# A change to a kernel

A Trainium2 kernel in raw Bass. Each change is traced through the code before it is run; then its result is given, and at the end why.

## The inputs

From the reference program:

~~~python
D_MODEL = 1024
BATCH = 1
SEQ = 1024
DEPTH = 1
DEC_BATCH = 8
DEC_SEQ = 16
PAST_LEN = 512
CHUNK = 64
Q_BLOCK = 128
MIX_DIM = D_MODEL
SSD_WIDTH = MIX_DIM // 2
SSD_HEADDIM = 64
SSD_HEADS = SSD_WIDTH // SSD_HEADDIM
SSD_GROUPS = 2
SSD_HPG = SSD_HEADS // SSD_GROUPS
SSD_STATE = 128
SSD_CONV = 4
SSD_CHUNK = CHUNK
SSD_CONV_DIM = SSD_WIDTH + 2 * SSD_GROUPS * SSD_STATE
DA_WIDTH = MIX_DIM - SSD_WIDTH
DA_DK = 64
DA_DV = 2 * DA_DK
DA_HEADS = DA_WIDTH // DA_DV
REL_BUCKETS = 32
REL_MAX_DIST = 128
D_FF = ((8 * D_MODEL // 3 + 127) // 128) * 128
FFN_CONV = 3
EPS = 1e-6
IN_DIM = SSD_WIDTH + SSD_CONV_DIM + SSD_HEADS + 3 * DA_WIDTH
SPLITS = [SSD_WIDTH,
          SSD_WIDTH + SSD_CONV_DIM,
          SSD_WIDTH + SSD_CONV_DIM + SSD_HEADS,
          SSD_WIDTH + SSD_CONV_DIM + SSD_HEADS + DA_WIDTH,
          SSD_WIDTH + SSD_CONV_DIM + SSD_HEADS + 2 * DA_WIDTH]
kernel_name = 'hybrid_ssd_diffattn_streaming_encoder_step'
~~~

The reference program's inputs, by name, type and shape:

~~~text
x_prompt: float32 [1, 1024, 1024]
x_sample: float32 [8, 16, 1024]
c_prompt: float32 [1, 1024]
c_sample: float32 [8, 1024]
cache_k: float32 [1, 8, 512, 4, 128]
cache_v: float32 [1, 8, 512, 4, 128]
state_ssm: float32 [1, 8, 8, 64, 128]
state_ssm_conv: float32 [1, 8, 3, 1024]
state_ffn_conv: float32 [1, 8, 2, 5632]
w_ada: float32 [1, 1024, 6144]
b_ada: float32 [1, 6144]
norm_mix_w: float32 [1, 1024]
w_in: float32 [1, 1024, 3080]
ssm_conv_w: float32 [1, 4, 1024]
ssm_conv_b: float32 [1, 1024]
ssm_dt_bias: float32 [1, 8]
ssm_a_log: float32 [1, 8]
ssm_d: float32 [1, 8]
ssm_norm_w: float32 [1, 512]
lambda_q1: float32 [1, 64]
lambda_k1: float32 [1, 64]
lambda_q2: float32 [1, 64]
lambda_k2: float32 [1, 64]
attn_subln_w: float32 [1, 128]
rel_bias: float32 [32, 4]
w_out: float32 [1, 1024, 1024]
norm_ffn_w: float32 [1, 1024]
w_up: float32 [1, 1024, 5632]
ffn_conv_w: float32 [1, 3, 5632]
ffn_conv_b: float32 [1, 5632]
w_down: float32 [1, 2816, 1024]
final_norm_w: float32 [1024]
~~~

## The kernel

This version passes the check below. Parts that the changes do not touch are left out, as marked.

~~~python
from contextlib import ExitStack
import numpy as np
import concourse.bass as bass
from concourse import mybir
F32 = mybir.dt.float32
F32R = mybir.dt.float32r
ALU = mybir.AluOpType
ACT = mybir.ActivationFunctionType
AX = mybir.AxisListType
P = 128
D = 1024
KT = D // P
SEQ, NB, TS, PAST = 1024, 8, 16, 512
T = SEQ + NB * TS
NT = T // P
NPT = SEQ // P
HS, HP, HN = 8, 64, 128
NH, DK, DV = 4, 64, 128
DFF = 2816
FT = DFF // P
NCOND = 1 + NB
# ... lines 22 to 25 left out
TG = 384
NG = T // TG
XB_W = 3 + SEQ + NB * (TS + 3)
def constants():
# ... lines 30 to 57 left out
    at, cols = 0, {}
    for k, v in c.items():
        cols[k] = (at, at + v.shape[1])
        at += v.shape[1]
    return np.concatenate([np.asarray(v, np.float32) for v in c.values()], 1), cols, onehot[0:32].astype(np.float32)
def build(nc, a, o):
# ... lines 64 to 69 left out
    gates_d = dram("gates_scratch", (2, NCOND, D))
    bias_d = dram("bias_scratch", (NH, 384))
    x2_d = dram("x2_scratch", (T, D))
# ... lines 73 to 75 left out
    def at(name, shape, off, dt=F32):
        n = int(np.prod(shape[1:])) * 4
        assert off + n <= top, (name, off + n - top)
        return nc.alloc_sbuf_tensor_at(name, shape, dt, offset=off)
    def keep(name, shape, dt=F32):
        off = cursor[0]
        cursor[0] = off + (int(np.prod(shape[1:])) * 4 + 31) // 32 * 32
        return at(name, shape, off, dt)
    class Region:
        def __init__(self, off, end):
            self.off, self.end = off, end
        def __call__(self, name, shape, dt=F32):
            off = self.off
            self.off = off + (int(np.prod(shape[1:])) * 4 + 31) // 32 * 32
            assert self.off <= self.end, (name, self.off - self.end)
            return at(name, shape, off, dt)
# ... lines 92 to 95 left out
    WR = keep("weights_raw", [P, 3, D])
    WH = [keep(f"weights_hi{i}", [P, D], F32R) for i in range(3)]
    WL = [keep(f"weights_lo{i}", [P, D], F32R) for i in range(3)]
    xr_off = cursor[0]
    XR = keep("x_rows", [P, 2, D])
# ... lines 101 to 124 left out
    R2 = R1 + 2 * KT * T * 4
    R3 = R2 + KT * T * 4
    R4 = R3 + 4 * T * 4
    r = Region(R1, top)
    CROW = r("cond_rows", [NCOND, D])
    CROWS = r("cond_silu", [NCOND, D])
    VROW = r("vector_rows", [21, P])
    BROW = r("b_ada_rows", [48, P])
    SROW = r("ssm_conv_rows", [29, D])
# ... lines 134 to 140 left out
    HH = r("h_hi", [P, KT, T], F32R)
    HL = r("h_lo", [P, KT, T], F32R)
    XIN = at("x_T", [P, NT, KT, P], R2)
    XBC = at("xbc_T", [P, 8, T], R2)
    ZT = at("z_T", [P, 4, T], R3)
    r = Region(R3, R4)
    UA = [r(f"w_ada_unit{i}", [P, D]) for i in range(4)]
    MRL = r("mod_rows_late", [P, 512])
    GR = at("gate_rows", [NCOND, 2, D], xr_off)
    r = Region(R4, top)
    XRAW = r("conv_in", [P, 2, XB_W])
    CACC = r("conv_acc", [P, 2, T])
# ... lines 153 to 155 left out
    DTROW = r("dt_by_heads", [HS, T])
    CT = r("cond_T", [P, KT, 32])
    XSQ = at("x_squares_unread", [P, 3, D], R4)
    TAILR = at("ssm_tail_rows", [27, D], xr_off)
# ... lines 160 to 175 left out
    QT = r("q_T", [P, NH, T])
    KTT = r("k_T", [P, NH, T])
    r = Region(R4, top)
    VTOK = r("v_rows", [P, NT, 512])
    tmpa_off = r.off
    TMPA = r("kv_tmp_a", [P, T])
# ... lines 182 to 184 left out
    TMPB = at("kv_tmp_b", [P, T], xr_off)
# ... lines 186 to 190 left out
    PR = r("probs", [P, 2, 2, D])
    attn_off = r.off
    ATT = r("attn", [P, 2, D])
# ... lines 194 to 202 stand in the diff
    r = Region(attn_off, attn_off + 8192)
    PSS = [r(f"probs_s{i}", [P, 528]) for i in range(2)]
    CSEL = r("combine", [P, 2, 64])
# ... lines 206 to 211 left out
    YH = at("y_hi", [P, KT, T], R2, F32R)
    YL = at("y_lo", [P, KT, T], R1, F32R)
    r = Region(R4, top)
# ... lines 215 to 224 stand in the diff
    FH = r("h2_hi", [P, KT, NA], F32R)
    FL = r("h2_lo", [P, KT, NA], F32R)
    GT = r("g_T", [P, FT, NA])
# ... lines 228 to 231 left out
    ff = r.off
# ... lines 233 to 237 left out
    SQJ = at("squares_unread", [P, D], ff - 4 * TG * 4)
    YSQR = XR[:, 0, :]
# ... lines 240 to 246 left out
    YA = r("y_new", [P, 3, D])
    r = Region((top - 16384) // 32 * 32, top)
    N2 = r("x2_normed", [P, 2, D])
    N2R = [r("h2_raw", [P, 2, KT, P])]
    r = Region(KEEP_END, KEEP_END + 2 * KT * NA * 4)
    FNW = r("final_norm_rows", [P, D])
    FGS = r("gate_ffn_sample", [P, D])
    h2b = r.off
# ... lines 255 to 257 left out
    FG = r("gate_ffn", [P, D])
    YT_ = r("y_tmp2", [P, 2, 512])
    FROWS = at("ffn_tail_rows", [18, 2 * DFF], h2b)
    ctx = ExitStack()
    with ctx:
        PS = ctx.enter_context(nc.psum_tensor("PS", [P, 8, 512], F32))
        sems = {}
        def sem(name):
            if name not in sems:
                sems[name] = ctx.enter_context(nc.semaphore(name))
            return sems[name]
# ... lines 269 to 273 left out
        def mark(ins, name):
            count[name] = count.get(name, 0) + 1
            ins.then_inc(sem(name), 1)
# ... lines 277 to 351 left out
        x_all = [a["x_prompt"][0, j * P:(j + 1) * P, :] for j in range(NPT)] + \
# ... lines 353 to 366 left out
        def _(sp):
# ... lines 368 to 389 left out
            setup(HB[:, 0, :], a["ssm_dt_bias"].to_broadcast([P, HS]))
            setup(HB[:, 1, :], a["ssm_a_log"].to_broadcast([P, HS]))
            setup(HB[:, 2, :], a["ssm_d"].to_broadcast([P, HS]))
            for i, n in enumerate(("lambda_q1", "lambda_k1", "lambda_q2", "lambda_k2")):
                setup(LQK[:, i, :], a[n].to_broadcast([P, DK]))
            ada_in(2)
            ada_in(3)
            def pair_in(i):
                sp.wait_ge(sem("ada_used"), 4 + max(0, i - 1))
                c0 = LATE_SECTIONS[i // 4] * D
                for t in range(2):
                    k = 2 * (i % 4) + t
                    sp.dma_start(UA[2 * (i % 2) + t][:, :], a["w_ada"][0, k * P:(k + 1) * P, c0:c0 + D])\
# ... lines 403 to 417 left out
        def _(pe):
# ... lines 419 to 567 left out
            def ssd_in(j):
                cols = slice(j * P, (j + 1) * P)
# ... lines 570 to 593 left out
            def ssd_out(j):
                cols = slice(j * P, (j + 1) * P)
# ... lines 596 to 804 left out
            for g in range(3):
                for f in range(KT):
# ... lines 807 to 811 left out
                    if f < 4:
                        pe.wait_ge(*((sem("yz_lo"), 1) if g == 0 else (sem("yz_lo_late"), g)))
                    else:
                        pe.wait_ge(sem("yo_lo"), ((f - 4) * T + (g + 1) * TG - 1) // 512 + 1)
                    for jj in range(3):
                        for half in range(2):
                            if f == 0 and g >= 1:
                                pe.wait_ge(sem("mix_out"), 6 * (g - 1) + 2 * jj + half + 1)
# ... lines 820 to 838 left out
            pe.wait_ge(sem("mix_out"), 18)
# ... lines 840 to 850 left out
                    pe.wait_ge(sem("h_lo"), 3 * (g + 1))
# ... lines 852 to 867 left out
            for s, (kind, grp, i) in enumerate(MIXED):
# ... lines 869 to 872 left out
                        pe.wait_ge(sem("h_lo"), NT)
# ... lines 874 to 877 left out
                gg, f = divmod(i, FT)
# ... lines 879 to 882 left out
                for jj in range(3):
                    for half in range(2):
                        if f == 0 and gg >= 1:
                            pe.wait_ge(sem("down_out"), 6 * (gg - 1) + 2 * jj + half + 1)
# ... lines 887 to 909 left out
        def _(ve):
# ... lines 911 to 964 left out
            def norm_tiles(n0, tiles, A, sh, nbuf, raw, banks, part=None):
                def raw_tile(jj):
                    for half in range(2):
                        ve.wait_ge(sem("h_turned"), 2 * (n0 + jj) + half + 1)
                        if jj >= 2 and half == 0:
                            ve.wait_ge(sem("h_lo"), n0 + jj - 1)
# ... lines 971 to 982 left out
                        else:
                            for k in range(4):
# ... lines 985 to 987 left out
                                shf = SCOL[:, sh, k0 + k, 1:NCOND].unsqueeze(2).to_broadcast([P, NB, TS])
# ... lines 989 to 994 left out
                for jj in range(first, end):
                    ve.wait_ge(sem("h_sd"), n0 + jj + 1)
                    ch(ve.reciprocal(STAT[:, 16 + jj:17 + jj], STAT[:, jj:jj + 1]))
                    out(ve.tensor_scalar(nbuf[:, jj % 2, :], XR[:, jj % 2, :], STAT[:, 16 + jj:17 + jj], None, ALU.mult),
# ... lines 999 to 1008 left out
            def late_out(s):
# ... lines 1010 to 1014 left out
                else:
                    out(ve.tensor_tensor(SCOL[:, s, :, :], PS[:, 6, 0:KT * NCOND].rearrange("p (k c) -> p k c", k=KT),
                                         BCOL[:, 8 * s + 8:8 * s + 16].unsqueeze(2).to_broadcast([P, KT, NCOND]),
                                         ALU.add), "ada_sum_out")
            for g in range(NG):
                if g == 2:
                    x4 = XIN[:, NPT, :, :].rearrange("p k (b t) -> p k b t", b=NB)
                    ch(ve.tensor_tensor(x4, x4, AM[:, :, 1:NCOND].unsqueeze(3).to_broadcast([P, KT, NB, TS]), ALU.mult))
                    out(ve.tensor_tensor(x4, x4, SCOL[:, 0, :, 1:NCOND].unsqueeze(3).to_broadcast([P, KT, NB, TS]), ALU.add),
# ... lines 1024 to 1030 left out
            out(ve.tensor_tensor(WDTL[:, :, :], WDT[:, :, :], WDTH[:, :, :].bitcast(F32), ALU.subtract), "wdt_split")
            for c in range(8):
                X = XRAW[:, c % 2, :]
                smp = X[:, 3 + SEQ:XB_W].rearrange("p (b t) -> p b t", b=NB)
                if c >= 2:
                    again(ve, "tails")
                mark(ve.memset(X[:, 0:3], 0.0), "dve_step")
# ... lines 1038 to 1042 left out
                As = A[:, SEQ:T].rearrange("p (b t) -> p b t", b=NB)
                for t in range(4):
                    w = SSMC[:, c, t:t + 1]
                    pi, si = X[:, t:t + SEQ], smp[:, :, t:t + TS]
# ... lines 1047 to 1058 left out
                mark(ve.tensor_copy(TAIL[:, c, 0:3], X[:, SEQ:SEQ + 3]), "dve_step")
# ... lines 1060 to 1068 left out
            ch(ve.tensor_tensor(DT[:, :, :], PS[:, 7, 0:NT * HS].rearrange("p (j h) -> p j h", j=NT),
                                HB[:, 0, :].unsqueeze(1).to_broadcast([P, NT, HS]), ALU.add))
# ... lines 1071 to 1076 left out
            ch(ve.scalar_tensor_tensor(out=DTA[:, :, :], in0=DT[:, :, :], scalar=-1.0,
                                       in1=HB[:, 3, :].unsqueeze(1).to_broadcast([P, NT, HS]),
                                       op0=ALU.mult, op1=ALU.mult))
            out(ve.tensor_copy(XD2[0][:, :].rearrange("p (h n) -> p h n", h=HS),
                               DTA[:, NPT, :].unsqueeze(2).to_broadcast([P, HS, HP])), "dve_once")
            ch(ve.tensor_tensor(LAM[:, 2:3], LAM[:, 1:2], LAM[:, 0:1], ALU.subtract))
# ... lines 1083 to 1093 left out
            def ssd_tile_in(j):
# ... lines 1095 to 1099 left out
                for h in range(HS):
                    ins = ve.tensor_scalar(seg[:, h, :], PS[:, 3 + h // 4, (h % 4) * P:(h % 4 + 1) * P],
                                           SM[:, j * 16 + h:j * 16 + h + 1], 0.0, ALU.subtract, ALU.min)
                    mark(ins, "dve_step" if h < HS - 1 else "seg")
                xs = heads(PS[:, 0, :])
                mark(ve.tensor_tensor(heads(XD[:, :]), xs, DT[:, j, :].unsqueeze(2).to_broadcast([P, HS, HP]), ALU.mult),
                     "xd")
                mark(ve.tensor_tensor(heads(YX[:, :]), xs, HB[:, 2, :].unsqueeze(2).to_broadcast([P, HS, HP]), ALU.mult),
# ... lines 1108 to 1111 left out
                for g in range(2):
                    ins = ve.tensor_tensor(s4[:, g, :, :], s4[:, g, :, :],
                                           CBM[:, g, :].unsqueeze(1).to_broadcast([P, 4, P]), ALU.mult)
                    mark(ins, "dve_step" if g == 0 else "ssd_m")
                again(ve, "ssd_read")
            def ssd_tile_out(j):
# ... lines 1118 to 1120 left out
                if j >= 1:
                    mark(ve.tensor_tensor(heads(Y2[:, :]), heads(PS[:, 6, :]),
                                          ESM[:, j * 16:j * 16 + 8].unsqueeze(2).to_broadcast([P, HS, HP]), ALU.mult),
                         "dve_step")
                if 1 <= j < NPT:
                    ve.wait_ge(sem("cd_exp"), j + 1)
                    mark(ve.tensor_tensor(heads(HT[:, :]), heads(HT[:, :]),
                                          CD[:, j % 2, :].unsqueeze(2).to_broadcast([P, HS, HP]), ALU.mult), "dve_step")
# ... lines 1129 to 1138 left out
                out(ve.tensor_tensor(ZT[:, :, j * P:(j + 1) * P], YX[:, :].rearrange("p (k n) -> p k n", k=4),
                                     ZT[:, :, j * P:(j + 1) * P], ALU.mult), "ssd_y")
# ... lines 1141 to 1154 left out
            for pr in range(4):
                if pr % 2 == 0:
                    if pr:
                        ve.wait_ge(sem("h_add"), pr)
                    out(ve.tensor_tensor(SEG[:, 1, :, :], BC2[0][:, pr // 2, :].unsqueeze(1).to_broadcast([P, NB, P]),
                                         C("inblk").unsqueeze(2).to_broadcast([P, NB, P]), ALU.mult), "b_blocks")
                h0 = H0[pr].rearrange("p (b n) -> p b n", b=NB)
                mark(ve.tensor_tensor(h0, h0, ESM[:, 144 + pr * NB:144 + (pr + 1) * NB].unsqueeze(2)
                                      .to_broadcast([P, NB, P]), ALU.mult), "dve_step")
# ... lines 1164 to 1175 left out
            def y_rows(j):
                for g in range(2):
                    y = ZT[:, 2 * g:2 * g + 2, j * P:(j + 1) * P]
                    mark(ve.tensor_scalar(y, y, SSY[:, 2 * j + g:2 * j + g + 1], None, ALU.mult),
                         "dve_step" if g == 0 else "yn")
            def y_cols(j):
                ve.wait_ge(sem("yn_turned"), j + 1)
                mark(ve.tensor_tensor(ZT[:, :, j * P:(j + 1) * P], PS[:, 3 + 4 * (j % 2), :].rearrange("p (k n) -> p k n", k=4),
                                      VCOL[:, 16:20].unsqueeze(2).to_broadcast([P, 4, P]), ALU.mult), "y_cols")
# ... lines 1185 to 1211 left out
            ch(ve.tensor_tensor(BIASP[:, :, P:2 * P], BIASP[:, :, P:2 * P],
                                C("future").unsqueeze(1).to_broadcast([P, NH, P]), ALU.add))
            ch(ve.tensor_copy(BH[:, :, :], BIASP[:, :, :]))
            out(ve.tensor_tensor(BL[:, :, :], BIASP[:, :, :], BH[:, :, :].bitcast(F32), ALU.subtract), "dve_once")
# ... lines 1216 to 1229 left out
            for s in range(NBK + 1):
                if s < NBK:
                    h, i = blocks[s]
                    W = (i + 1) * P
                    for m in range(2):
# ... lines 1235 to 1238 left out
                        mark(ve.tensor_reduce(MX[:, 2 * (s % 2) + m:2 * (s % 2) + m + 1], PSF[:, c0:c0 + W], AX.X,
# ... lines 1240 to 1249 left out
            for m in range(2):
                for h in range(NH):
                    ins = ve.tensor_copy(QBD[m * DK:(m + 1) * DK, h, :, m * TS:(m + 1) * TS],
                                         QT[m * DK:(m + 1) * DK, h, SEQ:T].rearrange("p (b t) -> p b t", b=NB))
# ... lines 1254 to 1275 left out
            for b in range(NB):
# ... lines 1277 to 1282 left out
                out(ve.tensor_reduce(MX[:, b % 2:b % 2 + 1], S, AX.X, ALU.max, negate=True), "row_max_s")
                if b + 1 < NB:
                    keys_out(b + 1)
                weights(b)
                if b >= 1:
                    o_rows(b - 1)
# ... lines 1289 to 1297 stand in the diff
                mark(ve.tensor_tensor(SQ[:, i % 4, :], o_c, o_c, ALU.mult), "o_sq")
            YLF = YL[:, :, :].rearrange("p k t -> p (k t)")
            YHF = YH[:, :, :].rearrange("p k t -> p (k t)")
            def o_normed(i):
# ... lines 1302 to 1308 left out
            def o_low(i):
                ve.wait_ge(sem("yo_hi"), i + 1)
                c0 = 4 * T + i * 512
                mark(ve.tensor_tensor(YLF[:, c0:c0 + 512], SQ[:, i % 4, :], YHF[:, c0:c0 + 512].bitcast(F32),
                                      ALU.subtract), "yo_lo")
            ve.wait_ge(*once("o_rstd"))
            for i in range(NT + 2):
                if i < NT:
                    o_normed(i)
                if i >= 2:
                    o_low(i - 2)
            def gate_and_add(bank_done, gates, X, tmp, read, added):
                def add(b):
                    ve.wait_ge(sem(read), count[read] - (1 if b < 5 else 0))
                    x = X[:, b // 2, (b % 2) * 512:(b % 2 + 1) * 512]
                    mark(ve.tensor_tensor(x, x, tmp[:, b % 2, :], ALU.add), added)
                for b in range(6):
                    bank_done(b)
                    if b >= 2:
                        again(ve, added)
                    mark(ve.tensor_tensor(tmp[:, b % 2, :], PS[:, b, :], gates[b // 2][:, (b % 2) * 512:(b % 2 + 1) * 512],
                                          ALU.mult), read)
                    if b >= 1:
                        add(b - 1)
                add(5)
                again(ve, added)
            ve.wait_ge(sem("gm_in"), 32)
            for g in range(3):
                def mix_done(b):
                    if b < 5:
                        ve.wait_ge(sem("out_bank"), 5 * g + b + 1)
                    else:
                        ve.wait_ge(sem("out_used"), (g + 1) * KT)
                    ve.wait_ge(sem(f"rows_in{b // 2}"), 16 * (g + 1))
                if g == 2:
                    norm_tiles(0, list(range(6)), AF, 2, N2, N2R[0], BANKS_2, 0)
                gate_and_add(mix_done, [GMS if 3 * g + jj == NPT else GMP for jj in range(3)], XA, XT_, "mix_out", "x_new")
                if g == 1:
                    ve.wait_ge(*once("ffn_turned"))
                    for half in range(2):
                        ch(ve.tensor_copy(FFNC[:, half * FT:(half + 1) * FT, :],
                                          PS[:, 6 + half, 0:FT * 20].rearrange("p (c n) -> p c n", c=FT)))
            norm_tiles(0, list(range(6)), AF, 2, N2, N2R[0], BANKS_2, 1)
            def late_normed(jj):
                ve.wait_ge(sem("h_sd"), 6 + jj + 1)
                ch(ve.reciprocal(STAT[:, 16 + jj:17 + jj], STAT[:, jj:jj + 1]))
                out(ve.tensor_scalar(XR[:, jj % 2, :], XR[:, jj % 2, :], STAT[:, 16 + jj:17 + jj], None, ALU.mult),
# ... lines 1356 to 1413 left out
            def late_raw(jj):
                def inc(ins, half):
                    out(ins, "h_raw")
                for half in range(2):
                    ve.wait_ge(sem("h_turned"), 2 * (6 + jj) + half + 1)
                    if jj >= 2 and half == 0:
                        ve.wait_ge(sem("h_lo"), 6 + jj - 1)
# ... lines 1421 to 1423 left out
                    for k in range(4):
# ... lines 1425 to 1427 left out
                        else:
                            d3 = dst[:, k, :].rearrange("p (b t) -> p b t", b=NB)
                            s3 = src[:, k * P:(k + 1) * P].rearrange("p (b t) -> p b t", b=NB)
                            ch(ve.tensor_tensor(d3, s3, AF[:, k0 + k, 1:NCOND].unsqueeze(2).to_broadcast([P, NB, TS]),
                                                ALU.mult))
                            ins = ve.tensor_tensor(d3, d3, SCOL[:, 2, k0 + k, 1:NCOND].unsqueeze(2)
                                                   .to_broadcast([P, NB, TS]), ALU.add)
# ... lines 1435 to 1438 left out
            def down_sum(gg):
                def down_done(b):
                    if b < 5:
                        ve.wait_ge(sem("down_bank"), 5 * gg + b + 1)
                    else:
                        ve.wait_ge(sem("down_used"), (gg + 1) * FT)
                    ve.wait_ge(sem(f"rows_in{b // 2}"), 16 * (3 + gg + 1))
                gate_and_add(down_done, [FGS if 3 * gg + jj == NPT else FG for jj in range(3)], YA, YT_,
                             "down_out", "y_sum")
            def y_final(gg):
                for jj in range(3):
                    ve.wait_ge(sem("y_sd"), 3 * gg + jj + 1)
                    ch(ve.reciprocal(STAT[:, 32 + jj:33 + jj], STAT[:, 36 + jj:37 + jj]))
                    out(ve.scalar_tensor_tensor(out=YA[:, jj, :], in0=YA[:, jj, :], scalar=STAT[:, 32 + jj:33 + jj],
                                                in1=FNW[:, :], op0=ALU.mult, op1=ALU.mult), "y_final")
            def w_lo(n):
# ... lines 1455 to 1457 left out
                mark(ve.tensor_tensor(WL[n % 3][:, :], WR[:, n % 3, :], WH[n % 3][:, :].bitcast(F32), ALU.subtract),
# ... lines 1459 to 1483 left out
        def _(ac):
# ... lines 1485 to 1489 left out
            def load(dst, src, name):
                dma_count[name] = dma_count.get(name, 0) + 16
                ac.dma_start(dst, src).then_inc(sem(name), 16)
            def of_samples(i):
                return bass.AP(gates_d.tensor, (i * NCOND + 1) * D, [[D, NB], [0, TS], [1, D]])
# ... lines 1495 to 1501 left out
            for j in range(NT):
                load(XIN[:, j, :, :], x_all[j].rearrange("p (k n) -> p k n", k=KT), f"x_in{j // 3}")
            ac.wait_ge(sem("cond_in"), 48)
            out(ac.activation(CROWS[:, :], CROW[:, :], ACT.Silu), "act_once")
            for g in range(3):
# ... lines 1507 to 1511 left out
                mark(ac.activation(STAT[:, 3 * g:3 * g + 3], STAT[:, 48 + 3 * g:51 + 3 * g], ACT.Sqrt, bias=C("eps"),
                                   scale=1.0 / D), "x_sd")
# ... lines 1514 to 1519 left out
            def norm_tiles(n0, tiles, src, nbuf, raw, hi, step_at=None):
                N = len(tiles)
                def fetch(jj):
                    load(XR[:, jj % 2, :], src(tiles[jj]), f"xr_in{jj % 2}")
# ... lines 1524 to 1529 left out
                def tile(jj):
# ... lines 1531 to 1533 left out
                    ch(ac.activation(nbuf[:, jj % 2, :], XR[:, jj % 2, :], ACT.Square, accum_out=STAT[:, 48 + jj:49 + jj]))
                    out(ac.activation(STAT[:, jj:jj + 1], STAT[:, 48 + jj:49 + jj], ACT.Sqrt, bias=C("eps"),
                                      scale=1.0 / D), "h_sd")
# ... lines 1537 to 1551 left out
            for g in range(NG):
                n = 3 if g < 2 else 2
                cols = slice(g * TG, g * TG + n * P)
                for k in range(KT):
                    ac.wait_ge(sem("mod_rows"), KT * g + k + 1)
                    mark(ac.activation(HH[:, k, cols].rearrange("p (j n) -> p j n", j=n), XIN[:, 3 * g:3 * g + n, k, :],
                                       ACT.Copy), "mod_hi")
            ac.wait_ge(sem("mod_sample"), 1)
            mark(ac.activation(HH[:, :, SEQ:T], XIN[:, NPT, :, :], ACT.Copy), "mod_hi")
            load(GR[:, 0, :], a["b_ada"][:, 2 * D:3 * D].to_broadcast([NCOND, D]), "wdt_in")
            load(GR[:, 1, :], a["b_ada"][:, 5 * D:6 * D].to_broadcast([NCOND, D]), "wdt_in")
            load(WDT[:, :, :], a["w_in"][0, :, 1536:1544].rearrange("(k p) n -> p k n", p=P), "wdt_in")
            def in_rows_out(n, g):
# ... lines 1565 to 1567 left out
                if n >= 8:
                    mark(ac.activation(ZT[:, n - 8, g * TG:(g + 1) * TG], src, ACT.Silu), "proj_out")
# ... lines 1570 to 1602 left out
            def h0_load(pr):
                load(H0[pr].rearrange("p (b n) -> p b n", b=NB), h0_d[pr * P:(pr + 1) * P, :, :], f"h0_in{pr}")
            ac.wait_ge(*once("sums_out"))
            out(ac.activation(ESM[:, :], SM[:, :], ACT.Exp), "act_once")
            def ssd_squares(j):
                ac.wait_ge(sem("ssd_y"), j + 1)
                for g in range(2):
                    ch(ac.activation(YSQ[:, :, :], ZT[:, 2 * g:2 * g + 2, j * P:(j + 1) * P], ACT.Square,
                                     accum_out=SSY[:, 2 * j + g:2 * j + g + 1]))
            for j in range(NT):
# ... lines 1613 to 1623 left out
                mark(ac.activation(ZT[:, :, j * P:(j + 1) * P], PS[:, 1, :].rearrange("p (k n) -> p k n", k=4), ACT.Copy),
# ... lines 1625 to 1634 left out
            for n in range(12, 24):
# ... lines 1636 to 1641 left out
                for g in range(NG):
# ... lines 1643 to 1645 left out
                    cols = slice(g * TG, (g + 1) * TG)
                    if i < 0:
                        ins = ac.activation(QT[:, n - 12, cols], src, ACT.Copy, scale=DK ** -0.5)
                    elif i < 4:
                        ins = ac.activation(KTT[:, i, cols], src, ACT.Copy)
                    else:
                        ins = ac.activation((TMPA if i % 2 == 0 else TMPB)[:, cols], src, ACT.Copy)
                    mark(ins, "proj_out")
            phase_end(ac, "proj_qkv")
            def kc_load(b):
                load(KC[:, b % 2, :, :], a["cache_k"][0, b].rearrange("(k p) h n -> p k (h n)", p=P), f"kc_in{b % 2}")
            def vc_load(b):
                load(VC[b % 2][:, :, :], a["cache_v"][0, b].rearrange("(k p) h n -> p k (h n)", p=P), f"vc_in{b % 2}")
# ... lines 1659 to 1679 left out
            def o_rows_out(t):
                h, i = blocks[t]
                ac.wait_ge(sem("o"), t + 1)
                mark(ac.activation(OT[:, h, i * P:(i + 1) * P], PS[:, 7, 0:P], ACT.Copy), "o_out")
# ... lines 1684 to 1700 left out
            def o_out(b):
                mark(ac.activation(OT[:, :, SEQ + b * TS:SEQ + (b + 1) * TS],
# ... lines 1703 to 1737 left out
            YHF = YH[:, :, :].rearrange("p k t -> p (k t)")
            def y_hi(g):
                cols = slice(g * TG, (g + 1) * TG)
                mark(ac.activation(YH[:, 0:4, cols], ZT[:, :, cols], ACT.Copy), "y_hi")
            def o_ln(i):
                ac.wait_ge(sem("o_sum"), i + 1)
                mark(ac.activation(RST[:, i, :], PS[:, 6 + i % 2, :], ACT.Ln, bias=C("eps"), scale=1.0 / DV), "o_ln")
            def o_hi(i):
# ... lines 1746 to 1751 stand in the diff
                for i in range(3 * f, 3 * f + 3):
                    o_ln(i)
                if f >= 1:
                    w_hi(N_OUT0 + f + 2)
                if f < 2:
                    y_hi(f + 1)
# ... lines 1758 to 1763 left out
            x2_tile = lambda j: x2_d[j * P:(j + 1) * P, :]
            for g in range(3):
                for f in range(KT):
                    if g or f >= 5:
                        w_hi(N_OUT0 + g * KT + f + 2)
                    if (g, f) == (0, 4):
                        ac.wait_ge(sem("yo_lo"), NT)
# ... lines 1771 to 1782 stand in the diff
                            load(XA[:, jj, :], x_all[3 * g + jj], f"rows_in{jj}")
                    if g == 2 and f in (1, 2, 4, 7):
                        if f == 1:
                            for jj in range(3):
                                ac.wait_ge(sem(f"rows_out{jj}"), 16)
                            ac.wait_ge(*once("ffn_turned"))
                        norm_tiles(0, list(range(6)), x2_tile, N2, N2R[0], FH[0], step_at=(1, 2, 4, 7).index(f))
            def last_norm(gg, tiles):
                for jj in range(3):
                    j = tiles[3 * gg + jj]
                    ac.wait_ge(sem("y_sum"), 2 * (j + 1))
                    ch(ac.activation(YSQR, YA[:, jj, :], ACT.Square, accum_out=STAT[:, 44 + jj:45 + jj]))
                    out(ac.activation(STAT[:, 36 + jj:37 + jj], STAT[:, 44 + jj:45 + jj], ACT.Sqrt, bias=C("eps"),
                                      scale=1.0 / D), "y_sd")
            for part in range(4, 8):
                norm_tiles(0, list(range(6)), x2_tile, N2, N2R[0], FH[0], step_at=part)
            for jj in range(3):
                ac.wait_ge(sem(f"rows_out{jj}"), 48)
            def late_fetch(jj):
                load(XR[:, jj % 2, :], x2_tile(6 + jj), f"xr_in{jj % 2}")
            def late_stats(jj):
                ac.wait_ge(sem(f"xr_in{jj % 2}"), dma_count[f"xr_in{jj % 2}"])
                junk = SQJ[:, :] if jj < 2 else YT_[:, :, :].rearrange("p a n -> p (a n)")
                ch(ac.activation(junk, XR[:, jj % 2, :], ACT.Square, accum_out=STAT[:, 48 + jj:49 + jj]))
                out(ac.activation(STAT[:, jj:jj + 1], STAT[:, 48 + jj:49 + jj], ACT.Sqrt, bias=C("eps"),
                                  scale=1.0 / D), "h_sd")
# ... lines 1809 to 1811 left out
            def g_hi(grp, i):
# ... lines 1813 to 1815 left out
                gg, f = divmod(i, FT)
                ac.wait_ge(sem("gated"), FT * grp + f + 1)
                mark(ac.activation(GH[i % 2][:, :], GT[:, f, gg * TG:(gg + 1) * TG], ACT.Copy), "g_hi")
# ... lines 1819 to 1847 left out
            for s, (kind, grp, i) in enumerate(MIXED):
# ... lines 1849 to 1880 left out
                if (kind, grp) == ("d", 0):
# ... lines 1882 to 1888 left out
                    if i == SPLIT_AT[2]:
                        load(FG[:, :], gates_d[1, 0:1, :].to_broadcast([P, D]), "fg_in")
                        load(FNW[:, :], a["final_norm_w"].rearrange("(o d) -> o d", o=1).to_broadcast([P, D]), "fg_in")
                        load(FGS[:, :], of_samples(1), "fg_in")
                        for jj in range(3):
                            load(YA[:, jj, :], x2_tile(jj), f"rows_in{jj}")
                    if i in (FT, 2 * FT - 1):
                        last_norm((i - FT) // (FT - 1), range(6))
                    if i == FT + 12:
                        for jj in range(3):
                            ac.wait_ge(sem(f"rows_out{jj}"), 16 * (3 + 1))
                            load(YA[:, jj, :], x2_tile(3 + jj), f"rows_in{jj}")
                if s == MIXED.index(("u", 1, 2 * FT - 1)) + 2:
                    silu(1, FT - 1)
                if (kind, grp, i) == ("d", 1, 8):
                    for jj in range(3):
                        ac.wait_ge(sem(f"rows_out{jj}"), 16 * (3 + 2))
                        load(YA[:, jj, :], x2_tile(6 + jj), f"rows_in{jj}")
            last_norm(2, range(9))
            phase_end(ac, "ffn")
        @block.gpsimd
        def _(gp):
            def w_lo(n):
# ... lines 1912 to 1916 left out
                mark(gp.tensor_tensor(WL[n % 3][:, :], WR[:, n % 3, :], WH[n % 3][:, :].bitcast(F32), ALU.subtract), "w_lo")
            def store(dst, src, name):
                gp.dma_start(dst, src).then_inc(sem(name), 16)
            gp.wait_ge(*once("bias_vec"))
            store(bias_d[:, :], BVEC[:, :], "bias_out")
# ... lines 1922 to 1925 left out
            def norm_tile(n0, jj, raw, hi, lo):
                gp.wait_ge(sem("h_hi"), n0 + jj + 1)
                c0 = jj * P
                mark(gp.tensor_tensor(lo[:, :, c0:c0 + P], raw[:, jj % 2, :, :],
                                      hi[:, :, c0:c0 + P].bitcast(F32), ALU.subtract), "h_lo")
            for g in range(NG):
                n = 3 if g < 2 else 2
                cols = slice(g * TG, g * TG + n * P)
                for k in range(KT):
                    gp.wait_ge(sem("mod_hi"), KT * g + k + 1)
                    mark(gp.tensor_tensor(HL[:, k, cols].rearrange("p (j n) -> p j n", j=n), XIN[:, 3 * g:3 * g + n, k, :],
                                          HH[:, k, cols].bitcast(F32).rearrange("p (j n) -> p j n", j=n), ALU.subtract),
                         "mod_lo")
            gp.wait_ge(sem("mod_hi"), 3 * KT + 1)
            mark(gp.tensor_tensor(HL[:, :, SEQ:T], XIN[:, NPT, :, :], HH[:, :, SEQ:T].bitcast(F32), ALU.subtract), "mod_lo")
            for n in range(12):
                w_lo(n + 2)
                if n in (1, 3):
                    gp.wait_ge(sem("ada_sum_out"), 4 + n // 2 + 1)
                    store(gates_d[n // 2], GR[:, n // 2, :], "gates_out")
            gp.wait_ge(*once("tail_rows"))
            store(o["ssm_conv_prompt"][0, 0], TAILR[0:3, :], "tails_stored")
            store(o["ssm_conv_sample"][0].rearrange("b t c -> (b t) c"), TAILR[3:27, :], "tails_stored")
            gp.wait_ge(sem("tails_stored"), 32)
            def store_state():
                gp.wait_ge(*once("state_rows"))
                store(o["ssm_prompt"][0, 0].rearrange("(q h) p n -> (h p) q n", q=4),
                      Y2[:, :].rearrange("p (q n) -> p q n", q=4), "state_stored")
            for j in range(NT):
                mask = C("upto_p" if j < NPT else "upto_s").unsqueeze(1).to_broadcast([P, 2, P])
# ... lines 1956 to 1962 left out
                mark(gp.tensor_tensor(XDE2[j % 2][:, :].rearrange("p (h n) -> p h n", h=HS),
                                      XD2[j % 2][:, :].rearrange("p (h n) -> p h n", h=HS),
                                      ESM[:, j * 16 + 8:j * 16 + 16].unsqueeze(2).to_broadcast([P, HS, HP]), ALU.mult),
# ... lines 1966 to 1969 left out
            for pr in range(4):
                gp.wait_ge(sem("h_new"), pr + 1)
                store(hs_d[pr * P:(pr + 1) * P, :, :], H0[pr].rearrange("p (b n) -> p b n", b=NB), "h_stored")
# ... lines 1973 to 1975 left out
            store(BREV3[:, :, :], bass.AP(bias_d.tensor, 0, [[1, P], [384, 3], [1, 256]]), "bias_in")
            store(BREV1[:, :], bass.AP(bias_d.tensor, 3 * 384, [[1, P], [1, 256]]), "bias_in")
            for h in range(NH):
                for m in range(2):
                    r0 = 32 * h + TS * m
                    store(BREVS[r0:r0 + TS, :], bass.AP(bias_d.tensor, h * 384 + 112, [[1, TS], [1, 144]]), "bias_in")
            kp_d = o["k_prompt"][0, 0].rearrange("(j p) h n -> p j h n", p=P)
            ks_d = o["k_sample"][0].rearrange("b t h n -> (b t) h n")
            for n in range(12, 24):
                w_lo(n + 2)
                h = n - 18
                if 0 <= h < NH:
                    gp.wait_ge(sem("kv_rows"), h + 1)
                    rows = (TMPA if h % 2 == 0 else TMPB)[:, :].rearrange("p (j n) -> p j n", j=NT)
                    store(kp_d[:, :, h, :], rows[:, 0:NPT, :], f"k_stored{h % 2}")
                    store(ks_d[:, h, :], rows[:, NPT, :], f"k_stored{h % 2}")
# ... lines 1992 to 1994 left out
            store(o["v_prompt"][0, 0].rearrange("(j p) h n -> p j (h n)", p=P), VTOK[:, 0:NPT, :], "v_stored")
            store(o["v_sample"][0].rearrange("b t h n -> (b t) (h n)"), VTOK[:, NPT, :], "v_stored")
            gp.wait_ge(sem("v_stored"), 32)
            phase_end(gp, "attn_prompt")
            phase_end(gp, "attn_sample")
            def x2_store(g):
                for jj in range(3):
                    gp.wait_ge(sem("x_new"), 6 * g + 2 * jj + 2)
                    j = 3 * g + jj
                    store(x2_d[j * P:(j + 1) * P, :], XA[:, jj, :], f"rows_out{jj}")
# ... lines 2005 to 2013 stand in the diff
                        x2_store(g - 1)
            x2_store(2)
            for jj in range(6):
# ... lines 2017 to 2019 left out
            def y_store(gg):
                for jj in range(3):
                    j = 3 * gg + jj
                    gp.wait_ge(sem("y_final"), j + 1)
                    store(y_rows[j], YA[:, jj, :], f"rows_out{jj}")
            def g_lo(grp, i):
                gp.wait_ge(sem("g_hi"), DN0[grp] + i + 1)
                gg, f = divmod(i, FT)
                mark(gp.tensor_tensor(GL[i % 2][:, :], GT[:, f, gg * TG:(gg + 1) * TG],
                                      GH[i % 2][:, :].bitcast(F32), ALU.subtract), "g_lo")
# ... lines 2030 to 2045 left out
                if (kind, grp, i) == ("d", 1, 3):
                    y_store(1)
            gp.wait_ge(sem("ftail_out"), FT // 2)
            store(o["ffn_conv_prompt"][0, 0], FROWS[0:2, :], "ftail_stored")
            store(o["ffn_conv_sample"][0].rearrange("b t c -> (b t) c"), FROWS[2:18, :], "ftail_stored")
            y_store(2)
            for jj in range(3):
                gp.wait_ge(sem(f"rows_out{jj}"), 16 * (3 + 3))
            gp.wait_ge(sem("ftail_stored"), 32)
            phase_end(gp, "ffn")
_INS = ['x_prompt', 'x_sample', 'c_prompt', 'c_sample', 'cache_k', 'cache_v', 'state_ssm', 'state_ssm_conv',
        'state_ffn_conv', 'w_ada', 'b_ada', 'norm_mix_w', 'w_in', 'ssm_conv_w', 'ssm_conv_b', 'ssm_dt_bias',
        'ssm_a_log', 'ssm_d', 'ssm_norm_w', 'lambda_q1', 'lambda_k1', 'lambda_q2', 'lambda_k2', 'attn_subln_w',
        'rel_bias', 'w_out', 'norm_ffn_w', 'w_up', 'ffn_conv_w', 'ffn_conv_b', 'w_down', 'final_norm_w']
_OUTS = [('y_prompt', (1, 1024, 1024)), ('y_sample', (8, 16, 1024)), ('k_prompt', (1, 1, 1024, 4, 128)),
# ... lines 2061 to 2079 left out
~~~

## The check

Each version is built for the chip and then run in the instruction-level simulator with its race detector on. The run must end, and the outputs must be finite and agree with the reference within bounds. A version can fail by a data race, a semaphore race, a deadlock, NaN or inf, wrong values, a read of memory that it has not written, or a refusal by the build. The simulator fills memory that was never written with NaN and refuses most reads of bytes that still belong to an earlier tile.

## Change 1, to the kernel above

~~~diff
--- before.py
+++ after.py
@@ -194,9 +194,9 @@
     r = Region(r.off, R2)
     KC = r("k_cache", [P, 2, 4, 512])
     VC = [r("v_cache_a", [P, 4, 512]), at("v_cache_b", [P, 4, 512], R2)]
-    OT = r("o_T", [P, NH, T])
     ATB = [r("attn_T_a", [P, D])]
     IDR = r("ident_r", [P, P], F32R)
+    OT = r("o_T", [P, NH, T])
     BIASP = at("bias_prompt", [P, NH, 256], R1)
     ATB.append(at("attn_T_b", [P, D], xr_off))
     KTS = at("k_cache_T", [P, 2, NH, 512], R1)
@@ -215,10 +215,11 @@
     SQ = r("o_squares", [P, 4, 512])
     RST = r("o_rstd", [P, NT, 512])
     r = Region(R1 + KT * T * 4, R2)
+    XA = r("x_new", [P, 3, D])
     GMP = r("gate_prompt", [P, D])
+    r.off += 512
+    XT_ = r("x_tmp", [P, 2, 512])
     GMS = r("gate_sample", [P, D])
-    XT_ = r("x_tmp", [P, 2, 512])
-    XA = r("x_new", [P, 3, D])
     FROW = at("ffn_conv_rows", [20, 2 * DFF], R4)
     r = Region(KEEP_END, top)
     NA = 768
@@ -1289,9 +1290,11 @@
             o_rows(NB - 1)
             phase_end(ve, "attn_sample")
             OTF = OT[:, :, :].rearrange("p h t -> p (h t)")
-            ve.wait_ge(sem("y_hi"), 1)
-            mark(ve.tensor_tensor(YL[:, 0:4, 0:TG], ZT[:, :, 0:TG], YH[:, 0:4, 0:TG].bitcast(F32), ALU.subtract), "yz_lo")
             for i in range(NT):
+                if i == 3:
+                    ve.wait_ge(sem("y_hi"), 1)
+                    mark(ve.tensor_tensor(YL[:, 0:4, 0:TG], ZT[:, :, 0:TG], YH[:, 0:4, 0:TG].bitcast(F32), ALU.subtract),
+                         "yz_lo")
                 if i >= 4:
                     ve.wait_ge(sem("o_sum"), i - 3)
                 o_c = OTF[:, i * 512:(i + 1) * 512]
@@ -1746,6 +1749,9 @@
                 ac.wait_ge(sem("yo_raw"), i + 1)
                 c0 = 4 * T + i * 512
                 mark(ac.activation(YHF[:, c0:c0 + 512], SQ[:, i % 4, :], ACT.Copy), "yo_hi")
+            for jj in range(3):
+                load(XA[:, jj, :], x_all[jj], f"rows_in{jj}")
+            load(GMP[:, :], gates_d[0, 0:1, :].to_broadcast([P, D]), "gm_in")
             y_hi(0)
             w_hi(N_OUT0 + 2)
             for f in range(3):
@@ -1771,12 +1777,8 @@
                         load(FROW[0:3, :], a["ffn_conv_w"][0], "ffn_rows")
                         load(FROW[3:4, :], a["ffn_conv_b"], "ffn_rows")
                         load(FROW[4:20, :], a["state_ffn_conv"][0].rearrange("b t c -> (b t) c"), "ffn_rows")
-                    if (g, f) == (0, 5):
-                        load(GMP[:, :], gates_d[0, 0:1, :].to_broadcast([P, D]), "gm_in")
+                    if (g, f) == (0, 4):
                         load(GMS[:, :], of_samples(0), "gm_in")
-                    if (g, f) == (0, 4):
-                        for jj in range(3):
-                            load(XA[:, jj, :], x_all[jj], f"rows_in{jj}")
                     if g >= 1 and f == 4:
                         for jj in range(3):
                             ac.wait_ge(sem(f"rows_out{jj}"), 16 * g)
@@ -2005,9 +2007,10 @@
             for g in range(3):
                 for f in range(KT):
                     w_lo(N_OUT0 + g * KT + f + 2)
-                    if g == 0 and f < 2:
-                        cols = slice((f + 1) * TG, (f + 2) * TG)
-                        gp.wait_ge(sem("y_hi"), f + 2)
+                    if g == 0 and f in (3, 5):
+                        y = f // 2
+                        cols = slice(y * TG, (y + 1) * TG)
+                        gp.wait_ge(sem("y_hi"), y + 1)
                         mark(gp.tensor_tensor(YL[:, 0:4, cols], ZT[:, :, cols], YH[:, 0:4, cols].bitcast(F32), ALU.subtract),
                              "yz_lo_late")
                     if g >= 1 and f == 1:
~~~

### Trace

1. Hunks in order.
- OT moves behind ATB[0] and IDR in the attention region.
- In the region at `R1 + KT * T * 4`, the order becomes XA, GMP, a 512-byte gap, XT_, GMS.
- On the vector engine, yz_lo moves into the o_sq loop at i == 3.
- On the scalar engine, the loads of XA (rows_in0..2) and GMP (gm_in) move before `y_hi(0)`.
- The GMS load moves from (0, 5) to (0, 4).
- On gpsimd, the yz_lo_late subtractions move from f = 0, 1 to f = 3, 5.

2. Addresses. R2 = R1 + 2*8*1152*4 = R1 + 73728. PR is 16384 bytes, ATT 8192, KC 16384, VC[0] 8192, OT 18432, ATB[0] 4096 and IDR 512, which makes 72192. The start of PR is not printed. R2 bounds it to R1 + 1536 at most, and the 512 gap fits a start at R1 exactly. Offsets from R1 are then:
- KC 24576..40960, VC[0] 40960..49152
- ATB[0] 49152..53248, IDR 53248..53760, OT 53760..72192
- XA 36864..49152, GMP 49152..53248, XT_ 53760..57856, GMS 57856..61952

Before the change, GMP, GMS and XT_ filled 36864..49152 and XA stood at 49152..61440. The new total of 25088 bytes fits in 36864.

3. Can the early loads hit live attention data? XA lies on KC[1] and VC[0], and GMP on ATB[0]. The scalar engine's phase end is in left-out lines. The next instruction, `y_hi(0)`, already writes YH at R2 over VC[1], the buffer of the last sample b = 7, and has no wait of its own. The order before this point is therefore needed by the old code too, though the line itself is unseen. IDR sits in the gap and XA/GMP end below OT, so the later OT reads are not touched.

4. Is gates_d written before GMP reads it? The store is `store(gates_d[n // 2], GR[:, n // 2, :], "gates_out")` at n = 1. GR shares xr_off with TAILR and with TMPB, which the scalar engine writes during the projections. That reuse needs the store finished, but the wait is not printed. Nothing printed contradicts it.

5. Do GMS and XT_ overwrite OT too early? GMS covers OT bytes 4096..8192, the chunks i = 2 and 3. At (0, 4) the scalar engine first runs `ac.wait_ge(sem("yo_lo"), NT)`. o_low(8) waits for yo_hi 9, which waits for yo_raw 9, so every o_normed is over. XT_ is first written in gate_and_add, after the vector engine has passed its own yo_hi 9 wait. Both are ordered. gm_in reaches 32 only when both loads have landed, so the two DMAs sharing it do no harm.

6. Can yz_lo at i == 3 close a cycle? For i = 0..2 the vector engine marks o_sq 1..3 without waiting. At i = 3 it waits for y_hi 1. The scalar engine issues y_hi(0) before any `o_ln`, so that count needs no o_sum. i = 4 then waits for o_sum 1, and the last trip, i = 8, for o_sum 5. o_ln(0..2) need squares that precede yz_lo. The PE lines placing o_sum are left out, but yz_lo depends on no PE result in this loop.

7. Gpsimd. f = 3 gives y = 1, columns 384..768, y_hi 2. f = 5 gives y = 2, columns 768..1152, y_hi 3. These are the old slices and counts. The PE needs yz_lo_late only for g = 1 and 2, while gpsimd reaches both from weight steps of g = 0. Those steps wait at most on g = 0 matmuls. There is no cycle, and the third weight slot is not blocked.

8. How long must XA stay intact, and what reuses its new bytes? In the last group, gpsimd runs `x2_store(2)`, whose DMAs read XA[:, 0..2] and increment rows_out0..2 to 48. The FFN region starts at KEEP_END with FH of 8*768*4 = 24576, FL of 24576, then GT. FL is thus KEEP_END + 24576..49152. The old XA at R1 + 49152 lay wholly beyond FL if KEEP_END is at most R1. The new XA at R1 + 36864 lies under FL unless R1 exceeds KEEP_END by 12288 or more.

9. Can that distance be 12288? WR, WH, WL and XR are live in the FFN and are allocated before KEEP_END: 3*12288 + 8192 = 45056. SQ and RST start at R4 = R1 + 129024 and end 26624 later, so R1 + 155648 is at most top. The Trainium skill's SBUF page gives about 208 KiB usable, 212992, if top follows it; its line is left out. R1 is then at most about 57,200 bytes into the usable space, leaving about 12,100 for the distance together with the constants, the columns such as SCOL, and other kept tiles. The distance stays below 12288, so FL and XA overlap, in the high k planes of FL.

10. Does anything order the FL write behind the store? Gpsimd's norm_tile waits only `gp.wait_ge(sem("h_hi"), n0 + jj + 1)` and then writes `lo[:, :, c0:c0 + P]` over all eight k planes. For jj = 0, h_hi follows from tile 0 of x2, stored in group 0, through ve raw and the ac copy. None of that needs rows_out to be 48. The scalar engine's `ac.wait_ge(sem(f"rows_out{jj}"), 48)` comes after the parts 4..7 of norm_tiles. It protected XA from GT, not from FL.

11. Does gpsimd issue order help? The store is only issued before the tensor op. The Trainium skill's DMA page ties landed data to the full completion count, and gpsimd has no printed wait on rows_out here. Lines 2017 to 2019, from the jj loop's body on, are left out. The old layout gave them no reason to hold such a wait.

12. Weighing. The moved semaphores and the new early loads hold up. The fault found is the new place of XA: x2_store(2) still reads it by DMA while the h2_lo writes of gpsimd go over the same bytes, with no semaphore between. It rests on the unprinted KEEP_END and top, bounded in step 9. No other fault comes earlier. The forecast is a data race between the group-2 x2 store and the first FL tiles.

Verdict before the run: it fails with a data race (chance of passing: 27 in 100).

### Result

The version failed with a data race.

~~~text
RaceCondition: Single-core race (core 0)
WRITE(h2_lo_166) without proper synchronization with prior op READ(x_new_160) that updates rows_out0 to 48, but this WRITE only waited on rows_out0 >= 32. The prior op is SDMA packets on SWDGE queue 0 (qPoolDynamic) engines 0,1,2,3,4,5,6,7,8,9,10,11,12,13,14,15 (#36 on engine 0).
Prior Instruction I-16582 :  PL DMACopy wait:S[x_new]>=14 out=[dt.float32@x2_scratch_set+786432:[[1024, 128], [1, 1024]]] in=[dt.float32@x_new_160_set:[[3072, 128], [1, 1024]]] queue=qPoolDynamic mode=Copy oob_is_err=True cce_op=AluOpType.bypass single_packet=False ant_dge_precooked=False  update:S[rows_out0]+=16
Current Instruction I-16588 :  PL TensorTensor wait:S[h_hi]>=1 out=[dt.float32r@h2_lo_166_set:[[6144, 128], [768, 8], [1, 128]]] in=[dt.float32@h2_raw_187_set:[[2048, 128], [1, 1024]], dt.float32@h2_hi_165_set:[[6144, 128], [768, 8], [1, 128]]] op=AluOpType.subtract  update:S[h_lo]++1
~~~

## Trying a fix

Step 10 found this fault: `h2_lo_166` overwrites `x_new_160` while the store bringing `rows_out0` to 48 may still read it; only 32 is known. The pool engine must await 48 on all three counts before its first h2_lo write, which keeps the new layout.

~~~diff
--- before.py
+++ after.py
@@ -2017,4 +2017,6 @@
                         x2_store(g - 1)
             x2_store(2)
+            for jj in range(3):
+                gp.wait_ge(sem(f"rows_out{jj}"), 48)
             for jj in range(6):
                 norm_tile(0, jj, N2R[0], FH[0], FL[0])
~~~

Each `rows_out` count gets 16 from each of three stores, so 48 means the last read of XA has landed before any FL write. The stores are already issued and need nothing later from the pool engine, so no cycle arises. No space is used. The remaining risk is a second fault the first one hid: GMP, XT_ and GMS now lie likely under GT, whose writers are mostly in left-out lines; the kept scalar wait for 48 should cover them. Chance of passing: 87 in 100.

The patched version passed the check.

The run confirms that waiting for all three `rows_out` counts closes the reported race without a deadlock; it was not run on a chip. The patch cures the fault and keeps the new layout. It gives up any overlap of the group-2 stores with the pool engine's first FL subtractions. Placing XA back at R1+49152 would mend it only if its early loads were moved back too: there XA would lie over OT at R1+53760, which the vector engine still reads for the squares. What the forecast calls likely about GT's writers rests on left-out lines, and no run tested those alone.

## Why change 1 failed

The deciding rule is that a buffer which an outgoing DMA reads may be overwritten by a compute instruction only once that DMA is known complete, here by its full completion count. Issue order on the same engine is not enough. Before the change the address kept these lines safe: XA stood at R1+49152, beyond FL if KEEP_END is at most R1.

A chip could be harmed: the Trainium skill's DMA page says that only the full completion count shows the transfer finished, so Pool can overwrite rows still being read, spoiling x2 tile 6 (not run).

The trace in hindsight. The forecast was right. Steps 8 to 10 decided it. The sums recount: 72192, 45056, R4 = R1 + 129024, and R1 at most about 57,200 bytes into the usable space.

Step 9 rests on the left-out `top` and the kept tiles; steps 8 and 9 also assume KEEP_END, which is not printed. Step 11 guessed that the left-out jj-loop lines hold no wait on rows_out. The message settles both doubts: it shows the overlap and a wait of only 32. Steps 3, 4 and 6 lean on unprinted waits. The results do not test those waits one by one; the patched version, which keeps the early loads and the moved yz_lo, passed the check.

To carry over. When a buffer that an outgoing DMA reads is moved within a region later reused, recompute its range against each later tenant, and check that each tenant's compute writes to those bytes are ordered, directly or through another engine, behind the store's completion, as its full completion count shows it here, not merely behind its issue on the same engine.
